# A change to a kernel

A Trainium2 kernel in raw Bass. Each change is traced through the code before it is run; then its result is given, and at the end why.

## The inputs

From the reference program:

~~~python
D_MODEL = 1024
BATCH = 1
SEQ = 512
DEPTH = 2
CHUNK = 64
Q_BLOCK = 128
N_HEADS = 8
QK_NOPE_DIM = 128
QK_ROPE_DIM = 64
V_HEAD_DIM = 128
Q_LORA_RANK = 512
KV_LORA_RANK = 256
ROPE_THETA = 10000.0
MAX_POS_OFFSET = 16384
CONV_WIDTH = 3
D_FF = ((8 * D_MODEL // 3 + 255) // 256) * 256
RMS_EPS = 1e-6
N_MLA_LAYERS = (DEPTH + 1) // 2
N_CONV_LAYERS = DEPTH // 2
MLA_IN_DIM = Q_LORA_RANK + KV_LORA_RANK + QK_ROPE_DIM
kernel_name = "hybrid_mla_shortconv_swiglu_trunk"
_drawn_inputs = setup_inputs
def setup_inputs(seed: int = 0) -> dict:
    key = jax.random.key(seed)
    ks = jax.random.split(key, 24)
    def w(k, shape, fan_in):
        return jax.random.normal(k, shape, jnp.float32) * (fan_in ** -0.5)
    def gain(k, shape):
        return 1.0 + 0.05 * jax.random.normal(k, shape, jnp.float32)
    x = jax.random.normal(ks[0], (BATCH, SEQ, D_MODEL), jnp.float32)
    offset = jax.random.randint(ks[1], (BATCH, 1), 0, MAX_POS_OFFSET, dtype=jnp.int32)
    positions = (offset + jnp.arange(SEQ, dtype=jnp.int32)[None, :]).astype(jnp.int32)
    L_a, L_b = N_MLA_LAYERS, N_CONV_LAYERS
    return {
        "x": x,
        "positions": positions,
        "mla_norm": gain(ks[2], (L_a, D_MODEL)),
        "mla_w_in": w(ks[3], (L_a, D_MODEL, MLA_IN_DIM), D_MODEL),
        "mla_g_cq": gain(ks[4], (L_a, Q_LORA_RANK)),
        "mla_g_ckv": gain(ks[5], (L_a, KV_LORA_RANK)),
        "mla_w_uq": w(ks[6], (L_a, Q_LORA_RANK, N_HEADS * (QK_NOPE_DIM + QK_ROPE_DIM)), Q_LORA_RANK),
        "mla_w_ukv": w(ks[7], (L_a, KV_LORA_RANK, N_HEADS * (QK_NOPE_DIM + V_HEAD_DIM)), KV_LORA_RANK),
        "mla_w_o": w(ks[8], (L_a, N_HEADS * V_HEAD_DIM, D_MODEL), N_HEADS * V_HEAD_DIM),
        "conv_norm": gain(ks[9], (L_b, D_MODEL)),
        "conv_w_in": w(ks[10], (L_b, D_MODEL, 3 * D_MODEL), D_MODEL),
        "conv_w": w(ks[11], (L_b, CONV_WIDTH, D_MODEL), CONV_WIDTH),
        "conv_w_out": w(ks[12], (L_b, D_MODEL, D_MODEL), D_MODEL),
        "ffn_norm": gain(ks[13], (DEPTH, D_MODEL)),
        "ffn_w_gate": w(ks[14], (DEPTH, D_MODEL, D_FF), D_MODEL),
        "ffn_w_up": w(ks[15], (DEPTH, D_MODEL, D_FF), D_MODEL),
        "ffn_w_down": w(ks[16], (DEPTH, D_FF, D_MODEL), D_FF),
        "final_norm": gain(ks[17], (D_MODEL,)),
    }
def setup_inputs(seed=0):
    import zlib
    import numpy as np
    out = dict(_drawn_inputs(seed))
    spreads = {}
    factors = {'mla_norm': 3.256,
     'mla_g_cq': 5.611,
     'mla_g_ckv': 3.639,
     'ffn_norm': 3.196,
     'conv_norm': 4.398}
    for name, (base, spread) in spreads.items():
        noise = np.random.default_rng([zlib.crc32(name.encode()), seed]).standard_normal(out[name].shape)
        drawn = base * np.exp(spread * noise) if base else spread * noise
        out[name] = __import__('jax').numpy.asarray(drawn.astype(out[name].dtype))
    for name, factor in factors.items():
        out[name] = (out[name] * factor).astype(out[name].dtype)
    return out
~~~

## The kernel

This version passes the check below. Parts that the changes do not touch are left out, as marked.

~~~python
from collections import Counter
from contextlib import ExitStack, contextmanager
import math
import numpy as np
import concourse.bass as bass
from concourse import mybir
F32 = mybir.dt.float32
F32R = mybir.dt.float32r
I32 = mybir.dt.int32
ALU = mybir.AluOpType
ACT = mybir.ActivationFunctionType
AX_X = mybir.AxisListType.X
ds = bass.ds
P = 128
SEQ = 512
TOK = SEQ // P
D = 1024
KD = D // P
HEADS, NOPE, ROPE, VDIM = 8, 128, 64, 128
QRANK, KVRANK = 512, 256
KQ, KKV = QRANK // P, KVRANK // P
D_FF = (8 * D // 3 + 255) // 256 * 256
KF = D_FF // P
CONV = 3
# ... lines 25 to 27 left out
SLOT = KD * 2 * P
PAIRS = HEADS // 2
DOWN_K = [range(0, 8), range(8, 16), range(16, KF)]
# ... lines 31 to 41 left out
FREQ, SIGN, HALF_PI, HEAD_MASK = N_VEC, N_VEC + 1, N_VEC + 2, N_VEC + 3
N_COLS = N_VEC + 5
# ... lines 44 to 47 left out
PT = [VV + TOK * 2 * VDIM, VV + TOK * 2 * VDIM + TOK * PT_STEP + P]
MASK_Q = PT[1] + TOK * PT_STEP + P
# ... lines 50 to 74 stand in the diff
X_PIECES = ((0, 1), (1, 2), (2, 4), (4, 6), (6, KD))
WARM_UP = 13
# ... lines 77 to 79 left out
W_O_BANKS, DOWN_BANKS, CONV_OUT_BANKS = ((4, 5), (2, 6)), ((4, 5), (6, 7)), ((0, 1), (2, 3))
GATE_BANK, UP_BANK = 4, 0
ROUND_USES = dict(b0=6, b1=3, b2=3, b3=3, b4=2, b5=2, b6=2, b7=4)
PROB = [[h * 1280 + x for x in (0, 128, 384, 768)] for h in range(2)]
def two_pi_parts():
    rest, parts = 2 * math.pi, []
# ... lines 86 to 91 left out
class Tally:
    def __init__(self):
        self.base, self.here, self.per, self.i = Counter(), Counter(), {}, None
    def add(self, name, k=1):
        self.here[name] += k
        return self.now(name)
    def now(self, name):
        n = self.base[name] + self.here[name]
        per = self.per.get(name, 0)
        return n if self.i is None or not per else self.i * per + n
    @contextmanager
    def loop(self, engine, rounds, **per):
        self.base, self.here = self.base + self.here, Counter()
        with engine.Fori(0, rounds) as i:
            self.per, self.i = per, i
            yield i
            assert dict(+self.here) == per, (dict(self.here), per)
        self.base += Counter({k: v * rounds for k, v in per.items()})
        self.here, self.per, self.i = Counter(), {}, None
# ... lines 111 to 116 left out
def build(nc, x, head_in, positions, weights_in, out):
    with ExitStack() as ctx:
        def sb(name, cols, dt=F32):
            return ctx.enter_context(nc.sbuf_tensor(name, [P, cols], dt))
        def sem(name):
            return ctx.enter_context(nc.semaphore(name))
        head = sb("head", -(-(N_COLS + KD * SEQ) // 16) * 16)
        vec, xT = head[:, 0:N_COLS], head[:, N_COLS:N_COLS + KD * SEQ]
        arena_at = nc.sbuf_base
        sb("arena", ARENA // 4)
        assert arena_at % 64 == 0 and nc.sbuf_base == arena_at + ARENA
# ... lines 128 to 134 stand in the diff
        inner, inner_lo = placed("inner", INNER_AT, KF * SEQ, F32), placed("inner_lo", INNER_AT, KF * SEQ)
        inner_hi = placed("inner_hi", INNER_HI_AT, KF * SEQ)
# ... lines 137 to 148 stand in the diff
        acc = sb("acc", SEQ)
        ident, ones = sb("ident", P), sb("ones", P)
        row_max, exp_bias, row_sum, row_inv = (placed(n, SOFTMAX_AT + 32 * i, 8, F32)
                                               for i, n in enumerate(("row_max", "exp_bias", "row_sum", "row_inv")))
        numbers = sb("numbers", 9 * TOK + 2)
        (token_rms, token_sum, x_scale, x_scale2, latent_sum, latent_rms, latent_scale, query_sum, query_scale) = (
            numbers[:, k * TOK:(k + 1) * TOK] for k in range(9))
# ... lines 156 to 162 stand in the diff
        x_tokens = [work[:, j % 3 * D:(j % 3 + 1) * D] for j in range(TOK)]
        query_squares = [acc[:, :], sq[:, :], work[:, 3 * SEQ:4 * SEQ], work[:, 4 * SEQ:5 * SEQ]]
# ... lines 165 to 175 left out
        def gain(name, m):
            return vec[:, ds(m + VEC[name], 1)] if not isinstance(m, int) else vec[:, VEC[name] + m:VEC[name] + m + 1]
# ... lines 178 to 196 left out
        drained = [sem(f"drained{b}") for b in range(8)]
        operand_ready = sem("operand_ready")
        hi_taken = sem("hi_taken")
        squared = sem("squared")
# ... lines 201 to 211 left out
        silu_done = sem("silu_done")
# ... lines 213 to 229 left out
        formed = [sem(f"formed{s}") for s in range(2)]
        sums_hi = [sem(f"sums_hi{s}") for s in range(2)]
# ... lines 232 to 238 stand in the diff
        block = ctx.enter_context(nc.Block())
        @block.sync
        def _(sp):
            T = Tally()
            def load_x(i):
                cols = slice(N_COLS + X_PIECES[i][0] * SEQ if i else 0, N_COLS + X_PIECES[i][1] * SEQ)
                sp.dma_start(head[:, cols], head_in[:, cols]).then_inc(x_loaded[i], 16)
# ... lines 246 to 249 left out
            def loads(c0, rounds, sizes):
                per = len(sizes)
# ... lines 252 to 293 left out
        def _(pool):
# ... lines 295 to 297 left out
            def do(instruction):
                instruction.then_inc(own, 1)
                n[0] += 1
                pool.wait_ge(own, n[0])
# ... lines 302 to 320 left out
            def split(s, n=SLOT):
                pool.wait_ge(hi_split[s], T.add(f"slot{s}") - 1)
                pool.tensor_tensor(w_lo[s][:, 0:n], raw[s][:, 0:n], w_hi[s][:, 0:n], ALU.subtract).then_inc(w_split[s], 1)
# ... lines 324 to 334 left out
        def _(pe):
            T = Tally()
            def open_bank(b):
                wait(pe, drained[b], T.add(f"b{b}") - 1)
            def taken(b):
                pe.wait_ge(drained[b], T.now(f"b{b}"))
            def product(o, lhs, rhs, start, stop):
                pe.matmul(o, lhs[0], rhs[0], start=start, stop=False, skip_group_check=True)
                pe.matmul(o, lhs[0], rhs[1], start=False, stop=False, skip_group_check=True)
                return pe.matmul(o, lhs[1], rhs[0], start=False, stop=stop, skip_group_check=True)
# ... lines 345 to 350 stand in the diff
                if first:
                    for b in banks:
                        open_bank(b)
# ... lines 354 to 360 stand in the diff
                                     first and n == 0, last and n == len(ks) - 1)
                return mm
            def stat(b, tiles):
                if tiles:
                    pe.wait_ge(squares_added, T.add("added", tiles))
                open_bank(b)
                pe.matmul(bank[b][:, :], ones[:, :], acc[:, :], start=True, stop=True).then_inc(stat_summed, 1)
# ... lines 368 to 407 left out
            made = KD
# ... lines 409 to 519 left out
            early, half = range(HEADS - 2), (HEADS - 2) // 2
# ... lines 521 to 542 left out
            def winograd(s, b0):
# ... lines 544 to 554 left out
                block_product(p, blocks, 1, X_B11, True).then_inc(product_done[1], 1)
                pe.wait_ge(sums_split[s], T.add(f"sums{s}"))
                block_product(q, block_sums, 0, X_T1, True).then_inc(product_done[5], 1)
                block_product(r, blocks, 2, X_B21, True).then_inc(product_done[2], 1)
                pe.wait_ge(product_copied, T.add("copied"))
                block_product(p, block_sums, 1, X_T2, False).then_inc(product_done[6], 1)
                pe.wait_ge(product_copied, T.add("copied"))
                block_product(q, block_sums, 2, X_B22, False).then_inc(product_done[3], 1)
                block_product(t, blocks, 3, X_T4, True)
# ... lines 564 to 577 stand in the diff
                with T.loop(pe, 2, slot0=3, slot1=3, b4=1, b5=1, b6=1, b7=1):
                    for c in range(6):
                        banks, ks = DOWN_BANKS[c // 3], DOWN_K[c % 3]
                        if c % 3 < 2:
                            chunk(c % 2, banks, INNER, ks, c % 3 == 0, False, ready=made if c < 3 else None)
                        else:
                            pe.wait_ge(w_split[c % 2], T.add(f"slot{c % 2}"))
                            for m, b in enumerate(banks):
                                for n, k in enumerate(ks):
                                    if c < 3 and m == 0:
                                        pe.wait_ge(operand_ready, made + k + 1)
# ... lines 589 to 591 left out
            made = ffn(made)
            for c in range(12):
                chunk(c % 2, [2 * (c % 3), 2 * (c % 3) + 1], A, ready=made if c == 0 else None)
                if c == 0:
                    stat(6, KD)
            made += KD
# ... lines 598 to 604 stand in the diff
            for m in range(KD // 2, KD):
                pe.wait_ge(weighted, m + 1)
# ... lines 607 to 611 left out
            pe.wait_ge(squares_added, T.add("added", KD))
# ... lines 613 to 619 left out
        def _(act):
            T = Tally()
            def split(s, n=SLOT):
                k = T.add(f"slot{s}")
                act.wait_ge(raw_loaded[s], (k - 1) * 16)
                act.wait_ge(chunk_done[s], k - 1)
                act.activation(w_hi[s][:, 0:n], raw[s][:, 0:n], ACT.Copy).then_inc(hi_split[s], 1)
# ... lines 627 to 629 left out
            def token_rms_of(b, width):
                act.wait_ge(stat_summed, T.add("stat"))
                act.activation(token_rms[:, :], bank[b][:, 0:TOK], ACT.Sqrt, bias=eps[:, 0:1], scale=1.0 / width).then_inc(drained[b], 1)
            def take(dst, src, scale=1.0):
                act.activation(dst, src, ACT.Copy, scale=scale).then_inc(hi_taken, 1)
            def square(src, dst, ring):
                if ring:
                    wait(act, squares_added, max(0, T.add("added") - ring))
                act.activation(dst, src, ACT.Square).then_inc(squared, 1)
# ... lines 639 to 647 stand in the diff
                        if m == m0:
                            act.wait_ge(x_loaded[i], 16)
                    take(tile(a_hi, m), tile(xT, m), gain("mla_norm", m))
            def first_split(i):
                act.wait_ge(piece_loaded[i], 16)
                act.activation(piece(w_hi, i), piece(raw, i), ACT.Copy).then_inc(piece_hi, 1)
# ... lines 654 to 707 left out
            for h in range(2):
                act.activation(tile(a_lo, KQ + KKV + h), tile(work, 2), ACT.Copy,
                               scale=vec[:, HEAD_MASK + h:HEAD_MASK + h + 1]).then_inc(key_ready, 1)
# ... lines 711 to 729 left out
            def exps(h):
                for qi in range(TOK):
                    act.wait_ge(max_ready, T.add("max"))
                    k, L = h * TOK + qi, (qi + 1) * P
                    act.activation(work[:, PROB[h][qi]:PROB[h][qi] + L], bank[qi][:, 0:L], ACT.Exp, bias=exp_bias[:, k:k + 1],
                                   scale=query_scale[:, qi:qi + 1], accum_out=row_sum[:, k:k + 1]).then_inc(drained[qi], 1)
# ... lines 736 to 774 left out
            split(1)
            exps(1)
            normalised(1)
# ... lines 778 to 798 stand in the diff
                act.wait_ge(chunk_done[s], k - 1)
                act.activation(block_hi[s][:, :], raw[s][:, :], ACT.Copy).then_inc(hi_split[s], 1)
            def sums_hi_of(s):
                act.activation(s_hi[s][:, :], sums, ACT.Copy).then_inc(sums_hi[s], 1)
            def copy(g, n):
                b = (GATE_BANK, UP_BANK)[g] + (n == 5)
                act.wait_ge(product_done[n], T.add(f"p{n}"))
                act.activation(copies[g][(1, 5, 6).index(n)], bank[b][:, 0:HT], ACT.Copy).then_inc(product_copied, 1)
            def copy_last(g):
                b = (GATE_BANK, UP_BANK)[g]
                act.wait_ge(drained[b + 2], T.add(f"b{b + 2}"))
                act.wait_ge(chunk_done[g], T.now(f"slot{g}"))
                act.activation(copies[g][0], bank[b][:, 0:HT], ACT.Copy).then_inc(drained[b], 1)
# ... lines 812 to 828 stand in the diff
                blocks_hi(0)
# ... lines 830 to 879 stand in the diff
                    for b in range(2):
                        act.wait_ge(drained[4 + b], T.add(f"b{4 + b}"))
                        act.activation(tile(work, 2 + b), tile(work, 4 + b), ACT.Copy,
                                       scale=tap(CONV - 1, c // 3 * 2 + b)).then_inc(taps_started, 1)
                split(c % 2)
# ... lines 885 to 891 stand in the diff
            for j in range(TOK):
                act.wait_ge(tokens_turned, j + 1)
                act.activation(y_half(j, 1), bank[j][:, :], ACT.Copy, scale=query_scale[:, j:j + 1]).then_inc(right_ready, 1)
        @block.vector
        def _(v):
            T = Tally()
            def do(instruction):
                instruction.then_inc(step, 1)
                T.add("step")
            def settle():
                v.wait_ge(step, T.now("step"))
            def drain(b, instruction):
                instruction.then_inc(drained[b], 1)
                T.add(f"b{b}")
            def ready(instruction):
                instruction.then_inc(operand_ready, 1)
                T.add("operand")
            def all_ready():
                v.wait_ge(operand_ready, T.now("operand"))
            def landed(*banks):
                for b in banks:
                    v.wait_ge(drained[b], T.now(f"b{b}"))
            def done(s):
                v.wait_ge(chunk_done[s], T.now(f"slot{s}"))
            def split(s, n=SLOT):
                v.wait_ge(hi_split[s], T.add(f"slot{s}") - 1)
                v.tensor_tensor(w_lo[s][:, 0:n], raw[s][:, 0:n], w_hi[s][:, 0:n], ALU.subtract).then_inc(w_split[s], 1)
# ... lines 919 to 930 stand in the diff
                do(v.memset(acc[:, :], 0.0))
                settle()
            def add_squares(buffers):
                for buf in buffers:
                    wait(v, squares_added, T.now("added"))
                    v.wait_ge(squared, T.add("squared"))
                    T.add("added")
                    v.tensor_tensor(acc[:, :], acc[:, :], buf, ALU.add).then_inc(squares_added, 1)
            def inverse_rms(b):
                v.wait_ge(rms_done, T.add("rms"))
                drain(b, v.reciprocal(rstd[:, :], bank[b][:, :]))
                landed(b)
            def scaled(m, b):
# ... lines 944 to 1050 left out
            def rotary_queries():
                taken()
                taken()
                rest = sq[:, :]
# ... lines 1055 to 1130 left out
            turned(0, range(TOK))
            turned(1, range(TOK))
# ... lines 1133 to 1152 stand in the diff
                a21, a11, a12, a22 = blocks
                v.wait_ge(raw_loaded[s], T.now(f"slot{s}") * 16)
                wait(v, sums_split[1 - s], T.now(f"sums{1 - s}"))
                do(v.tensor_tensor(s1, a21, a22, ALU.add))
                settle()
                do(v.tensor_tensor(s2, s1, a11, ALU.subtract))
                do(v.tensor_tensor(a21, a11, a21, ALU.subtract))
                settle()
                v.tensor_tensor(s4, a12, s2, ALU.subtract).then_inc(formed[s], 1)
            def forms_split(s):
                v.wait_ge(hi_split[s], T.add(f"slot{s}") - 1)
# ... lines 1164 to 1223 stand in the diff
                b = (GATE_BANK, UP_BANK)[g] + 2
                drain(b, v.tensor_tensor(dst(0, 0), bank[b][:, 0:HT], copies[g][0], ALU.add))
            def top_right(g, dst):
                v.wait_ge(product_copied, T.add("copied", 2))
                v.wait_ge(product_done[3], T.add("p3"))
                b = (GATE_BANK, UP_BANK)[g] + 1
                drain(b, v.tensor_tensor(dst(0, 1), bank[b][:, 0:HT], copies[g][2], ALU.add))
# ... lines 1231 to 1236 left out
            def inner_product(f, m, banks):
                landed(*banks)
                v.wait_ge(silu_done, T.add("silu"))
                t = at(inner, f + m)
                v.tensor_tensor(t, t, tile(work, 3 + m), ALU.mult).then_inc(inner_ready, 1)
                T.add("inner")
            def winograd_round(f, last=False):
                def up_half(m, half):
                    return inner[:, ds(f * SEQ + (m * SEQ + half * HT), HT)]
                forms_split(1)
                top_left(0, gate_half)
# ... lines 1248 to 1254 stand in the diff
                    forms_split(0)
                top_left(1, up_half)
                if last:
                    inner_rests(range(2))
                else:
                    forms(1)
# ... lines 1261 to 1267 stand in the diff
                for b in range(2):
                    do(v.tensor_copy(at(u_hi, f + b), tile(work, w + b)))
                settle()
                for b in range(2):
                    ready(lo(at(u_lo, f + b), tile(work, w + b), at(u_hi, f + b)))
            def inner_rests(ms):
# ... lines 1274 to 1288 stand in the diff
                    for m in ms:
                        v.tensor_scalar(final_x(m), tile(xT, m), gain("final_norm", m), None, ALU.mult).then_inc(weighted, 1)
                def down_round(m, last):
                    for c in range(6):
                        if c % 3 == 2:
# ... lines 1294 to 1312 stand in the diff
                            v.wait_ge(w_split[c % 2], T.now(f"slot{c % 2}"))
                        if last and c == 2:
                            weigh(range(KD // 2))
# ... lines 1316 to 1338 stand in the diff
                done(c % 2)
                if c == 0:
                    inverse_rms(6)
# ... lines 1342 to 1364 left out
                for b in range(2):
                    do(v.tensor_tensor(B[b], B[b], y[b], ALU.mult))
# ... lines 1367 to 1374 stand in the diff
            for j in range(TOK):
                v.wait_ge(tokens_turned, TOK + j + 1)
                v.tensor_scalar(y_half(j, 0), bank[TOK + j][:, :], query_scale[:, j:j + 1], None, ALU.mult).then_inc(left_ready, 1)
def columns(w, cols):
    return w.reshape(-1, P, w.shape[1])[:, :, cols].transpose(1, 0, 2).reshape(P, -1)
def block_order(chunk):
    a = chunk.reshape(P, K_PAIRS, 2, 2, P)
    return np.concatenate([a[:, :, k, m].reshape(P, -1) for k, m in ((0, 1), (0, 0), (1, 0), (1, 1))], axis=1)
def weight_stream(w):
# ... lines 1384 to 1391 left out
    def pair(weight, h, parts):
# ... lines 1393 to 1399 left out
    for layer in range(2):
        if layer == 1:
# ... lines 1402 to 1404 left out
            for m in range(KD // 2):
                yield columns(w["conv_w_out"][0], span(m * 2 * P))
# ... lines 1407 to 1413 stand in the diff
def kernel(**inputs):
    import concourse.bacc as bacc
# ... lines 1416 to 1419 left out
    for c, chunk in enumerate(chunks):
# ... lines 1421 to 1438 left out
    result = run_bass_kernel_spmd(nc, [arrays], core_ids=[0])
    return result.results[0]["out"][None]
~~~

## The check

Each version is built for the chip and then run in the instruction-level simulator with its race detector on. The run must end, and the outputs must be finite and agree with the reference within bounds. A version can fail by a data race, a semaphore race, a deadlock, NaN or inf, wrong values, a read of memory that it has not written, or a refusal by the build. The simulator fills memory that was never written with NaN and refuses most reads of bytes that still belong to an earlier tile. The race detector takes semaphore waits and drains, with what follows from them, as order. Queue order serves between TensorE's matmuls and transposes, except in the row-tile case below; on another engine it does not order a compute instruction's write after an earlier compute instruction's read, whatever the distance. It also counts as data races, when nothing orders them, two engines on one PSUM bank and 32-partition quadrant, reads included; two matmuls from different row tiles of one tiling mode into one bank and quadrant; and two Pool instructions in which different Q7 cores both read or both write the same 16 partitions, the cores being counted from each operand's start partition. A wait on an engine's compute instruction covers its earlier compute instructions. Most reads of SBUF or PSUM bytes last written under another tensor's name are refused, padding included.

## Change 1, to the kernel above

~~~diff
--- before.py
+++ after.py
@@ -50,25 +50,24 @@
 MASK_K = MASK_Q + P
 MID_TILES = (MASK_K + P) // SEQ
 CKV = (HEADS - KKV) * SEQ
-PLAIN_ROUNDS = 3
 K_PAIRS = KD // 2
 HT = SEQ // 2
 BLOCK = K_PAIRS * P
-X_B11, X_B21, X_B22, X_T1, X_T2, X_T3, X_T4, X_FORMS = range(8)
+X_B11, X_B12, X_B21, X_B22, X_T1, X_T2, X_T3, X_T4, X_FORMS = range(9)
 X_PAIR = X_FORMS * HT
 TILE_BYTES = SEQ * 4
 PHASE = 256
-SUMS_AT = [32, 6 * TILE_BYTES + 32]
-FORMS_AT = 12 * TILE_BYTES + 64
-INNER_AT = 40 * TILE_BYTES + PHASE
-BLOCK_OFF = 32 // 4
-INNER_HI_AT = 0
-FFN_IN_AT = INNER_AT + 2 * PLAIN_ROUNDS * TILE_BYTES
-MIXER_IN_AT = KF * TILE_BYTES
-CONV_AT = HEAD_OUT_AT = (0, KD * TILE_BYTES)
-SIN_AT, SQ_AT, SOFTMAX_AT = 16 * TILE_BYTES, 17 * TILE_BYTES, 18 * TILE_BYTES
-MID_AT = [(38 + i * MID_TILES) * TILE_BYTES for i in range(2)]
-ARENA = (38 + 2 * MID_TILES) * TILE_BYTES
+PLACE = 32
+SUMS_AT = [0, 6 * TILE_BYTES]
+FORMS_AT = 12 * TILE_BYTES + PLACE
+INNER_AT = FORMS_AT + 2 * K_PAIRS * X_PAIR * 4
+INNER_HI_AT = PLACE
+HELD = 5
+MIXER_IN_AT = 2 * MID_TILES * TILE_BYTES + PLACE
+MID_AT = [i * MID_TILES * TILE_BYTES + PLACE for i in range(2)]
+CONV_AT = HEAD_OUT_AT = (INNER_AT, INNER_AT + KD * TILE_BYTES)
+SIN_AT, SQ_AT, SOFTMAX_AT = (INNER_AT + (2 * KD + i) * TILE_BYTES for i in range(3))
+ARENA = INNER_AT + KF * TILE_BYTES
 PI_BELOW = 3.1415925
 ROUND = 1.5 * 2.0 ** 23
 FIRST_PIECES = ((0, 0, 256), (0, 256, 512), (0, 512, 1024), (0, 1024, 2048), (1, 0, KR_N))
@@ -128,7 +127,6 @@
         def placed(name, at, cols, dt=F32R):
             return nc.alloc_sbuf_tensor_at(name, [P, cols], dt, offset=arena_at + at)
         a_hi, a_lo = (placed(n, MIXER_IN_AT + i * KD * TILE_BYTES, KD * SEQ) for i, n in enumerate(("a_hi", "a_lo")))
-        f_hi, f_lo = (placed(n, FFN_IN_AT + i * KD * TILE_BYTES, KD * SEQ) for i, n in enumerate(("f_hi", "f_lo")))
         mid_hi, mid_lo = (placed(n, at, MID_TILES * SEQ) for n, at in zip(("mid_hi", "mid_lo"), MID_AT))
         oo_hi, oo_lo = (placed(n, at, HEADS * SEQ) for n, at in zip(("oo_hi", "oo_lo"), HEAD_OUT_AT))
         u_hi, u_lo = (placed(n, at, KD * SEQ) for n, at in zip(("u_hi", "u_lo"), CONV_AT))
@@ -137,12 +135,12 @@
         x_hi, x_lo = (placed(n, FORMS_AT + i * K_PAIRS * X_PAIR * 4, K_PAIRS * X_PAIR) for i, n in enumerate(("x_hi", "x_lo")))
         s_hi, s_lo = ([placed(f"{n}{s}", SUMS_AT[s] + i * 3 * BLOCK * 4, 3 * BLOCK) for s in range(2)]
                       for i, n in enumerate(("s_hi", "s_lo")))
-        x_form = [placed(f"x_form{i}", SUMS_AT[i], X_PAIR + HT, F32) for i in range(2)]
+        x_form = [placed(f"x_form{i}", SUMS_AT[i], X_PAIR, F32) for i in range(2)]
         sin, sq = placed("sin", SIN_AT, SEQ, F32), placed("sq", SQ_AT, SEQ, F32)
         raw = [sb(f"raw{s}", SLOT) for s in range(2)]
-        split_slots = [sb(f"split{s}", 2 * SLOT + (PHASE // 4, 2 * BLOCK_OFF)[s], F32R) for s in range(2)]
-        w_hi, w_lo = ([t[:, i * SLOT:(i + 1) * SLOT] for t in split_slots] for i in range(2))
-        block_hi, block_lo = ([t[:, BLOCK_OFF + i * SLOT:BLOCK_OFF + (i + 1) * SLOT] for t in split_slots] for i in range(2))
+        split_slots = [sb(f"split{s}", 2 * SLOT + (PHASE, PLACE)[s] // 4, F32R) for s in range(2)]
+        block_hi, block_lo = ([t[:, i * SLOT:(i + 1) * SLOT] for t in split_slots] for i in range(2))
+        w_hi, w_lo = ([t[:, PLACE // 4 + i * SLOT:PLACE // 4 + (i + 1) * SLOT] for t in split_slots] for i in range(2))
         work = sb("work", 6 * SEQ)
         cos = sb("cos", SEQ)
         rstd = sb("rstd", SEQ)
@@ -156,7 +154,7 @@
         eps, act_scratch = numbers[:, 9 * TOK:9 * TOK + 1], numbers[:, 9 * TOK + 1:9 * TOK + 2]
         bank = [ctx.enter_context(nc.psum_tensor(f"bank{b}", [P, SEQ], F32)) for b in range(8)]
         A, MID, HEAD_OUT = (a_hi, a_lo), (mid_hi, mid_lo), (oo_hi, oo_lo)
-        FFN_IN, CONV_IN, INNER, X = (f_hi, f_lo), (u_hi, u_lo), (inner_hi, inner_lo), (x_hi, x_lo)
+        CONV_IN, INNER, X = (u_hi, u_lo), (inner_hi, inner_lo), (x_hi, x_lo)
         LATENT = tuple(t[:, CKV:CKV + KKV * SEQ] for t in HEAD_OUT)
         def tile(t, m, n=SEQ):
             return t[:, m * SEQ:m * SEQ + n]
@@ -232,7 +230,8 @@
         sums_split = [sem(f"sums_split{s}") for s in range(2)]
         product_done = {n: sem(f"product{n}_done") for n in (1, 2, 3, 5, 6)}
         product_copied = sem("product_copied")
-        x_formed, x_hi_made, x_split = sem("x_formed"), sem("x_hi_made"), sem("x_split")
+        x_scaled, x_formed, x_hi_made, x_split = sem("x_scaled"), sem("x_formed"), sem("x_hi_made"), sem("x_split")
+        gate_scaled, result_added = sem("gate_scaled"), sem("result_added")
         inner_ready = sem("inner_ready")
         step = sem("step")
         own = sem("own")
@@ -345,6 +344,9 @@
             def slot(s, c0):
                 return w_hi[s][:, c0:c0 + P], w_lo[s][:, c0:c0 + P]
             def operand(buf, k):
+                if buf is X:
+                    c = k // 2 * X_PAIR + k % 2 * SEQ
+                    return x_hi[:, c:c + SEQ], x_lo[:, c:c + SEQ]
                 return tile(buf[0], k), tile(buf[1], k)
             def chunk(s, banks, buf, ks=range(KD), first=True, last=True, ready=None, n0=0):
                 pe.wait_ge(w_split[s], T.add(f"slot{s}"))
@@ -354,7 +356,9 @@
                 k_tiles(s, banks, buf, ks, first, last, ready, n0).then_inc(chunk_done[s], 1)
             def k_tiles(s, banks, buf, ks, first, last, ready=None, n0=0):
                 for n, k in enumerate(ks):
-                    if ready is not None:
+                    if ready is not None and buf is X:
+                        pe.wait_ge(x_split, ready + k // 2 * 2 + 1)
+                    elif ready is not None:
                         pe.wait_ge(operand_ready, ready + k + 1)
                     for m, b in enumerate(banks):
                         mm = product(bank[b][:, :], slot(s, ((n0 + n) * len(banks) + m) * P), operand(buf, k),
@@ -564,14 +568,11 @@
                 pe.wait_ge(product_copied, T.add("copied"))
                 block_product(p, blocks, 0, X_T3, False).then_inc(chunk_done[s], 1)
             def ffn(made):
-                for f in range(PLAIN_ROUNDS):
-                    chunk(0, [0, 1], FFN_IN, ready=None if f else made)
-                    if f == 0:
-                        stat(4, KD)
-                    chunk(1, [2, 3], FFN_IN)
-                made += KD
-                pe.wait_ge(x_split, T.add("x", K_PAIRS))
-                with T.loop(pe, KF // 2 - PLAIN_ROUNDS, slot0=1, slot1=1, sums0=1, sums1=1, copied=6,
+                chunk(0, [0, 1], X, ready=T.now("x"))
+                stat(4, KD)
+                chunk(1, [2, 3], X)
+                pe.wait_ge(x_split, T.add("x", 2 * K_PAIRS))
+                with T.loop(pe, KF // 2 - 1, slot0=1, slot1=1, sums0=1, sums1=1, copied=6,
                             b0=1, b1=1, b2=1, b3=1, b4=1, b5=1, b6=1, b7=1):
                     winograd(0, GATE_BANK)
                     winograd(1, UP_BANK)
@@ -598,7 +599,6 @@
             with T.loop(pe, 2, slot0=1, slot1=1, b0=1, b1=1, b2=1, b3=1):
                 for s in range(2):
                     chunk(s, CONV_OUT_BANKS[s], CONV_IN, ready=made)
-            made += KD
             made = ffn(made)
             for j in range(TOK):
                 open_bank(j)
@@ -639,9 +639,6 @@
             def banks_used(uses):
                 for b, n in uses.items():
                     T.add(b, n)
-            def square_drained(b, src, dst, ring):
-                act.wait_ge(drained[b], T.add(f"b{b}"))
-                square(src, dst, ring)
             def take_x(ms):
                 for m in ms:
                     for i, (m0, _) in enumerate(X_PIECES):
@@ -778,21 +775,45 @@
             turned(0, range(TOK))
             turned(1, range(TOK))
             banks_used(dict(b0=6, b1=2, b2=2, b3=3, b6=1, b7=4))
-            def residuals(banks, per, sizes, last=False):
+            def residuals(banks, per, sizes, last=False, norm=None):
                 chunks = KD // 2 * per
                 for c in range(chunks):
-                    pair = c // per
+                    pair, s = c // per, c % 2
+                    if norm:
+                        x_operands(pair, banks[pair % len(banks)], norm, lambda: split(s, sizes[0]))
+                        continue
                     if not last or c < chunks - 2:
-                        split(c % 2, sizes[c % len(sizes)])
+                        split(s, sizes[c % len(sizes)])
                     if c % per == per - 1:
                         for h, b in enumerate(banks[pair % len(banks)]):
-                            square_drained(b, tile(xT, 2 * pair + h), tile(work, 4 + h), 2)
-            def silu(m, b):
-                act.wait_ge(drained[b], T.add(f"b{b}"))
+                            act.wait_ge(result_added, T.add("result"))
+                            T.add(f"b{b}")
+                            square(tile(xT, 2 * pair + h), tile(work, 4 + h), 2)
+            def x_operands(k, banks, norm, split_next):
+                buf, half = x_form[k % 2], X_PAIR // 2
+                def part_hi(n):
+                    cols = slice(k * X_PAIR + n * half, k * X_PAIR + (n + 1) * half)
+                    act.activation(x_hi[:, cols], buf[:, n * half:(n + 1) * half], ACT.Copy).then_inc(x_hi_made, 1)
+                if k == 0:
+                    split_next()
+                if k > 1:
+                    act.wait_ge(x_split, T.now("x") + 2 * (k - 1))
+                for h, b in enumerate(banks):
+                    act.wait_ge(drained[b], T.add(f"b{b}"))
+                    act.activation(tile(buf, h), tile(xT, 2 * k + h), ACT.Copy, scale=gain(norm, 2 * k + h)).then_inc(x_scaled, 1)
+                act.wait_ge(x_scaled, T.add("scaled", 2))
+                part_hi(0)
+                for h in range(2):
+                    square(tile(xT, 2 * k + h), tile(work, 4 + h), 2)
+                if k > 0:
+                    split_next()
+                act.wait_ge(x_formed, T.add("formed_x"))
+                part_hi(1)
+                if k == K_PAIRS - 1:
+                    T.add("x", 2 * K_PAIRS)
+            def silu(m):
+                act.wait_ge(gate_scaled, T.add("gated"))
                 act.activation(tile(work, 3 + m), tile(work, 3 + m), ACT.Silu).then_inc(silu_done, 1)
-            def x_hi_of(k):
-                act.wait_ge(x_formed, T.add("x"))
-                act.activation(x_hi[:, k * X_PAIR:(k + 1) * X_PAIR], x_form[k % 2][:, 0:X_PAIR], ACT.Copy).then_inc(x_hi_made, 1)
             def blocks_hi(s):
                 k = T.add(f"slot{s}")
                 act.wait_ge(formed[s], T.add(f"formed{s}"))
@@ -812,17 +833,19 @@
                 T.add(f"b{b}")
             def inner_his(ms, ready):
                 for m in ms:
-                    if m >= 2 * PLAIN_ROUNDS:
-                        act.wait_ge(inner_ready, ready + m + 1)
+                    if m > 1:
+                        act.wait_ge(inner_ready, ready + m - 1)
                     take(tile(inner_hi, m), tile(inner, m))
             def gate(copy_first=False):
                 if copy_first:
                     copy(0, 1)
+                    copy(0, 5)
                 blocks_hi(1)
                 if not copy_first:
                     copy(0, 1)
                 sums_hi_of(1)
-                copy(0, 5)
+                if not copy_first:
+                    copy(0, 5)
                 copy(0, 6)
                 copy_last(0)
             def up():
@@ -830,50 +853,42 @@
                 copy(1, 1)
                 sums_hi_of(0)
                 copy(1, 5)
-                silu(0, GATE_BANK + 1)
-                silu(1, GATE_BANK + 3)
+                silu(0)
+                silu(1)
                 copy(1, 6)
                 copy_last(1)
             def ffn(layer):
                 idle_sqrt()
                 rms(4, D)
-                for f in range(PLAIN_ROUNDS):
-                    if f < PLAIN_ROUNDS - 1:
-                        split(0)
-                    act.wait_ge(drained[1], T.add("b1"))
-                    for m in range(2):
-                        act.activation(tile(work, 3 + m), tile(work, 3 + m), ACT.Silu).then_inc(silu_done, 1)
-                    if f < PLAIN_ROUNDS - 1:
-                        x_hi_of(2 * f)
-                        split(1)
-                        x_hi_of(2 * f + 1)
-                    else:
-                        blocks_hi(0)
-                        sums_hi_of(0)
-                banks_used(dict(b0=PLAIN_ROUNDS, b2=PLAIN_ROUNDS, b3=PLAIN_ROUNDS, b4=1))
-                rest = KF // 2 - PLAIN_ROUNDS
+                blocks_hi(0)
+                sums_hi_of(0)
+                act.wait_ge(drained[1], T.add("b1"))
+                for m in range(2):
+                    act.activation(tile(work, 3 + m), tile(work, 3 + m), ACT.Silu).then_inc(silu_done, 1)
+                banks_used(dict(b0=1, b2=1, b3=1, b4=1))
+                rest = KF // 2 - 1
                 gate(copy_first=True)
                 up()
-                with T.loop(act, rest - 2, slot0=1, slot1=1, formed0=1, formed1=1, p1=2, p5=2, p6=2, b0=1, b2=1, b4=1, b5=1, b6=1, b7=1):
+                with T.loop(act, rest - 2, slot0=1, slot1=1, formed0=1, formed1=1, p1=2, p5=2, p6=2, gated=2, b0=1, b2=1, b4=1, b6=1):
                     gate()
                     up()
                 gate()
                 split(0)
                 copy(1, 1)
                 copy(1, 5)
-                silu(0, GATE_BANK + 1)
-                silu(1, GATE_BANK + 3)
-                ready = layer * (KF - 2 * PLAIN_ROUNDS) - 2 * PLAIN_ROUNDS
+                silu(0)
+                silu(1)
+                ready = layer * (KF - 2)
                 inner_his(range(2), ready)
                 copy(1, 6)
-                inner_his(range(2, 6), ready)
+                inner_his(range(2, HELD), ready)
                 copy_last(1)
-                inner_his(range(6, 12), ready)
+                inner_his(range(HELD, 12), ready)
                 split(1)
                 inner_his(range(12, KF), ready)
-                banks_used({f"b{UP_BANK + b}": rest for b in (1, 3)})
+                banks_used({f"b{b}": rest for g in (GATE_BANK, UP_BANK) for b in (g + 1, g + 3)})
                 residuals(DOWN_BANKS, 3, DOWN_AHEAD, layer == 1)
-            residuals(W_O_BANKS, 1, [SLOT])
+            residuals(W_O_BANKS, 1, [SLOT], norm="ffn_norm0")
             ffn(0)
             for c in range(12):
                 if c % 3 == 2:
@@ -885,7 +900,7 @@
                 if c == 0:
                     rms(6, D)
             banks_used(dict(b0=4, b1=4, b2=4, b3=4, b6=1))
-            residuals(CONV_OUT_BANKS, 1, [SLOT])
+            residuals(CONV_OUT_BANKS, 1, [SLOT], norm="ffn_norm1")
             ffn(1)
             token_rms_of(7, D)
             act.wait_ge(token_scaled, 1)
@@ -919,12 +934,11 @@
             def at(t, m):
                 return t[:, ds(m * SEQ, SEQ)]
             def normed(name, ms):
-                hi, rest = A if name == "conv_norm" else FFN_IN
                 for m in ms:
-                    do(v.tensor_scalar(at(hi, m), at(xT, m), gain(name, m), None, ALU.mult))
+                    do(v.tensor_scalar(at(a_hi, m), at(xT, m), gain(name, m), None, ALU.mult))
                 settle()
                 for m in ms:
-                    ready(v.scalar_tensor_tensor(at(rest, m), at(xT, m), gain(name, m), at(hi, m).bitcast(F32),
+                    ready(v.scalar_tensor_tensor(at(a_lo, m), at(xT, m), gain(name, m), at(a_hi, m).bitcast(F32),
                                                  ALU.mult, ALU.subtract))
             def clear_acc():
                 wait(v, squares_added, T.now("added"))
@@ -1133,20 +1147,48 @@
             heads((HEADS - 2) * SEQ)
             def add_result(b, m):
                 drain(b, v.tensor_tensor(at(xT, m), bank[b][:, :], at(xT, m), ALU.add))
-            def next_operands(banks, ms, name):
-                landed(*banks)
+            def add_scaled(b, m):
+                t = tile(work, b % 2)
+                drain(b, v.tensor_tensor(t, bank[b][:, :], rstd[:, :], ALU.mult))
+                landed(b)
+                v.tensor_tensor(at(xT, m), t, at(xT, m), ALU.add).then_inc(result_added, 1)
+                T.add("result")
+            def added():
+                v.wait_ge(result_added, T.now("result"))
+            def next_operands(ms, name):
+                added()
                 if name:
                     normed(name, ms)
                 add_squares([tile(work, 4), tile(work, 5)])
-            def conv_out():
-                with T.loop(v, 2, slot0=1, slot1=1, b0=1, b1=1, b2=1, b3=1, step=4, squared=4, added=4, operand=4) as i:
-                    for s in range(2):
-                        banks, ms = (2 * s, 2 * s + 1), [i * 4 + (2 * s + k) for k in range(2)]
-                        done(s)
-                        for b, m in zip(banks, ms):
-                            add_result(b, m)
-                        next_operands(banks, ms, "ffn_norm1")
-                        split(s)
+            def x_forms(k):
+                buf = x_form[k % 2]
+                b11, b12, b21, b22, t1, t2, t3, t4 = (buf[:, n * HT:(n + 1) * HT] for n in range(X_FORMS))
+                v.wait_ge(x_scaled, T.add("scaled", 2))
+                do(v.tensor_tensor(t1, b12, b11, ALU.subtract))
+                do(v.tensor_tensor(t3, b22, b12, ALU.subtract))
+                settle()
+                do(v.tensor_tensor(t2, b22, t1, ALU.subtract))
+                settle()
+                v.tensor_tensor(t4, b21, t2, ALU.subtract).then_inc(x_formed, 1)
+            def x_rest_of(k, n):
+                half = X_PAIR // 2
+                cols, own = slice(k * X_PAIR + n * half, k * X_PAIR + (n + 1) * half), slice(n * half, (n + 1) * half)
+                v.wait_ge(x_hi_made, T.add("x"))
+                v.tensor_tensor(x_lo[:, cols], x_form[k % 2][:, own], x_hi[:, cols], ALU.subtract).then_inc(x_split, 1)
+            def mixer_out(all_banks):
+                for c in range(K_PAIRS):
+                    banks = all_banks[c % 2]
+                    done(c % 2)
+                    for h, b in enumerate(banks):
+                        add_result(b, 2 * c + h)
+                    if c == 0:
+                        split(0)
+                    x_forms(c)
+                    x_rest_of(c, 0)
+                    add_squares([tile(work, 4), tile(work, 5)])
+                    if c > 0:
+                        split(c % 2)
+                    x_rest_of(c, 1)
             def forms(s):
                 blocks = [raw[s][:, k * BLOCK:(k + 1) * BLOCK] for k in range(4)]
                 s1, s2, s4 = (sums[:, k * BLOCK:(k + 1) * BLOCK] for k in range(3))
@@ -1164,60 +1206,23 @@
                 v.tensor_tensor(block_lo[s][:, :], raw[s][:, :], block_hi[s][:, :], ALU.subtract).then_inc(w_split[s], 1)
                 v.wait_ge(sums_hi[s], T.add(f"sums{s}"))
                 v.tensor_tensor(s_lo[s][:, :], sums, s_hi[s][:, :], ALU.subtract).then_inc(sums_split[s], 1)
-            def x_forms(name, k):
-                buf = x_form[k % 2]
-                def form(n):
-                    return buf[:, n * HT:(n + 1) * HT]
-                b11, b21, b22, t1, t2, t3, t4, b12 = (form(n) for n in range(X_FORMS + 1))
-                halves = buf[:, :].rearrange("p (n c) -> p n c", c=HT)[:, 0:X_FORMS + 1:X_FORMS, :]
-                if k > 1:
-                    v.wait_ge(x_split, T.now("x") - 1)
-                do(v.scalar_tensor_tensor(halves, tile(xT, 2 * k).rearrange("p (n c) -> p n c", c=HT), gain(name, 2 * k),
-                                          rstd[:, :].rearrange("p (n c) -> p n c", c=HT), ALU.mult, ALU.mult))
-                do(v.scalar_tensor_tensor(buf[:, X_B21 * HT:(X_B22 + 1) * HT], tile(xT, 2 * k + 1), gain(name, 2 * k + 1),
-                                          rstd[:, :], ALU.mult, ALU.mult))
-                settle()
-                do(v.tensor_tensor(t1, b12, b11, ALU.subtract))
-                do(v.tensor_tensor(t3, b22, b12, ALU.subtract))
-                settle()
-                do(v.tensor_tensor(t2, b22, t1, ALU.subtract))
-                settle()
-                v.tensor_tensor(t4, b21, t2, ALU.subtract).then_inc(x_formed, 1)
-            def x_forms_split(k):
-                v.wait_ge(x_hi_made, T.add("x"))
-                cols = slice(k * X_PAIR, (k + 1) * X_PAIR)
-                v.tensor_tensor(x_lo[:, cols], x_form[k % 2][:, 0:X_PAIR], x_hi[:, cols], ALU.subtract).then_inc(x_split, 1)
-            def plain_round(f, name):
+            def plain_round():
+                forms(0)
                 done(0)
-                all_ready()
-                if f == 0:
-                    inverse_rms(4)
-                landed(2, 3)
+                inverse_rms(4)
                 scaled(3, 0)
                 scaled(4, 1)
-                if f > 0:
-                    x_forms_split(2 * f - 1)
-                if f < PLAIN_ROUNDS - 1:
-                    split(0)
-                    x_forms(name, 2 * f)
-                else:
-                    forms(0)
+                forms_split(0)
+                forms(1)
+                done(1)
                 for b in range(2):
                     v.wait_ge(silu_done, T.add("silu"))
-                    do(v.tensor_tensor(tile(work, 3 + b), tile(work, 3 + b), rstd[:, :], ALU.mult))
-                settle()
-                if f == PLAIN_ROUNDS - 1:
-                    forms_split(0)
-                    forms(1)
-                done(1)
-                for b in range(2):
-                    drain(2 + b, v.tensor_tensor(tile(inner, 2 * f + b), bank[2 + b][:, :], tile(work, 3 + b), ALU.mult))
-                if f == PLAIN_ROUNDS - 1:
-                    landed(2, 3)
-                else:
-                    x_forms_split(2 * f)
-                    split(1)
-                    x_forms(name, 2 * f + 1)
+                    drain(2 + b, v.tensor_tensor(tile(inner, b), bank[2 + b][:, :], tile(work, 3 + b), ALU.mult))
+                landed(2, 3)
+            def gate_times_rms(m, banks):
+                landed(*banks)
+                t = tile(work, 3 + m)
+                v.tensor_tensor(t, t, rstd[:, :], ALU.mult).then_inc(gate_scaled, 1)
             def top_left(g, dst):
                 v.wait_ge(product_copied, T.add("copied"))
                 v.wait_ge(product_done[2], T.add("p2"))
@@ -1248,7 +1253,9 @@
                 if not last:
                     forms(0)
                 top_right(0, gate_half)
+                gate_times_rms(0, (GATE_BANK + 1, GATE_BANK + 2))
                 bottom(0, gate_half)
+                gate_times_rms(1, (GATE_BANK + 3,))
                 if last:
                     split(0)
                 else:
@@ -1261,7 +1268,7 @@
                 top_right(1, up_half)
                 inner_product(f, 0, (UP_BANK + 1, UP_BANK + 2))
                 if last:
-                    inner_rests(range(2, 6))
+                    inner_rests(range(2, HELD))
                 bottom(1, up_half)
                 inner_product(f, 1, (UP_BANK + 3,))
             def inner_operands(f, w):
@@ -1274,15 +1281,14 @@
                 for m in ms:
                     taken()
                     ready(lo(tile(inner_lo, m), tile(inner, m), tile(inner_hi, m)))
-            def ffn(norm, name):
-                for f in range(PLAIN_ROUNDS):
-                    plain_round(f, norm)
-                with T.loop(v, KF // 2 - PLAIN_ROUNDS - 1, slot0=1, slot1=1, sums0=1, sums1=1, copied=6, p2=2, p3=2, silu=2,
+            def ffn(name):
+                plain_round()
+                with T.loop(v, KF // 2 - 2, slot0=1, slot1=1, sums0=1, sums1=1, copied=6, p2=2, p3=2, silu=2,
                             inner=2, step=8, b0=1, b1=1, b2=1, b3=1, b4=1, b5=1, b6=1, b7=1) as i:
-                    winograd_round(i * 2 + 2 * PLAIN_ROUNDS)
+                    winograd_round(i * 2 + 2)
                 winograd_round(KF - 2, last=True)
                 clear_acc()
-                inner_rests(range(6, 12))
+                inner_rests(range(HELD, 12))
                 split(1)
                 inner_rests(range(12, KF))
                 def weigh(ms):
@@ -1294,19 +1300,19 @@
                             pair = c // 3
                             banks, ms = DOWN_BANKS[pair], [m + (2 * pair + k) for k in range(2)]
                             v.wait_ge(tile_summed, T.add("summed"))
-                            add_result(banks[0], ms[0])
+                            add_scaled(banks[0], ms[0])
                             if last and pair == 1:
-                                landed(banks[0])
+                                added()
                                 weigh([ms[0]])
                                 add_squares([tile(work, 4)])
                             done(c % 2)
-                            add_result(banks[1], ms[1])
+                            add_scaled(banks[1], ms[1])
                             if last and pair == 1:
-                                landed(banks[1])
+                                added()
                                 weigh([ms[1]])
                                 add_squares([tile(work, 5)])
                             else:
-                                next_operands(banks, ms, name)
+                                next_operands(ms, name)
                         if not (last and c >= 4):
                             split(c % 2, DOWN_AHEAD[c])
                         if last and c in (2, 3):
@@ -1316,23 +1322,14 @@
                         if last and c == 3:
                             weigh(range(KD // 2, KD - 2))
                 if name:
-                    with T.loop(v, 2, slot0=3, slot1=3, summed=2, b4=1, b5=1, b6=1, b7=1, step=4, squared=4, added=4, operand=4) as i:
+                    with T.loop(v, 2, slot0=3, slot1=3, summed=2, result=4, b4=1, b5=1, b6=1, b7=1, step=4, squared=4, added=4, operand=4) as i:
                         down_round(i * 4, False)
                 else:
                     down_round(0, False)
                     down_round(4, True)
             clear_acc()
-            for c in range(4):
-                banks, ms = W_O_BANKS[c % 2], (2 * c, 2 * c + 1)
-                done(c % 2)
-                for b, m in zip(banks, ms):
-                    add_result(b, m)
-                if c == 0:
-                    split(0)
-                next_operands(banks, ms, "ffn_norm0")
-                if c > 0:
-                    split(c % 2)
-            ffn("ffn_norm0", "conv_norm")
+            mixer_out(W_O_BANKS)
+            ffn("conv_norm")
             for c in range(12):
                 m, part = c // 3 * 2, c % 3
                 all_ready()
@@ -1367,8 +1364,8 @@
                 settle()
                 inner_operands(m, 0)
                 split(c % 2)
-            conv_out()
-            ffn("ffn_norm1", None)
+            mixer_out(CONV_OUT_BANKS)
+            ffn(None)
             v.wait_ge(drained[7], T.add("b7"))
             v.reciprocal(query_scale[:, :], token_rms[:, :]).then_inc(token_scaled, 1)
             v.wait_ge(token_scaled, 1)
@@ -1407,7 +1404,7 @@
         for f in range(KF // 2):
             for part in ("ffn_w_gate", "ffn_w_up"):
                 chunk = columns(w[part][layer], span(f * 2 * P))
-                yield chunk if f < PLAIN_ROUNDS else block_order(chunk)
+                yield block_order(chunk) if f else chunk
         for m in range(KD // 2):
             for ks in DOWN_K:
                 yield columns(w["ffn_w_down"][layer][ks[0] * P:(ks[-1] + 1) * P], span(m * 2 * P))
~~~

### Trace

1. Hunks in order.
- Constants: X forms become eight with X_B12 added; `PLAIN_ROUNDS` goes; SUMS_AT, FORMS_AT, INNER_AT, INNER_HI_AT, MIXER_IN_AT, MID_AT, CONV_AT, SIN/SQ/SOFTMAX and ARENA move; HELD = 5.
- Buffers: f_hi/f_lo go; x_form is X_PAIR wide; w_* and block_* exchange offsets in split_slots.
- Semaphores x_scaled, gate_scaled, result_added are added.
- PE: operand(X), k_tiles waits on x_split, ffn has one plain round.
- ACT: residuals/x_operands, silu on gate_scaled, inner_his, gate order, ffn.
- DVE: add_scaled, x_forms, x_rest_of, mixer_out, plain_round, gate_times_rms, inner_rests, down_round.
- Host: the first round of gate/up is plain order.

2. Layout, bytes. HT = 256, X_FORMS = 8, X_PAIR = 2048 columns = 8192 B. With range(9) unpacked over nine names, `X_FORMS` = 8. SUMS_AT = 0 and 12288; s_hi/s_lo each 3·512·4 = 6144 B, so a set fills 12288 and both end at 24576. FORMS_AT = 24608. x_hi/x_lo take 4·8192 = 32768 each, ending at 90144 = INNER_AT. KF = 2816/128 = 22 (8·1024//3 = 2730, rounded to 2816). inner takes 45056, ending at 135200 = ARENA. inner_hi at 32, ending 45088; inner_lo shares INNER_AT with inner. The old arena was (38+2·MID_TILES) tiles; MID_TILES rests on omitted lines, so its total cannot be formed.

3. Alignment. ARENA = 135200 = 64·2112.5. The sb helper passes ARENA // 4 = 33800 columns, and the printed check is `assert arena_at % 64 == 0 and nc.sbuf_base == arena_at + ARENA`. Does the allocator pad 135200? It is a multiple of 32 (4225·32). The head is rounded to 16 columns, 64 B, yet the old split1 had 2·SLOT+16 columns, and the row buffers are 8 columns or 32 B in softmax. `numbers` has 38 columns = 152 B. The old ARENA was a multiple of 2048 and gives no granule. The new split1 has 2·SLOT+8 columns, also a multiple of 32 B. The code plainly uses 32 as PLACE, and head's 64 rounding serves the arena_at assertion; 32 B padding fits all. No printed line shows a coarser granule.

4. Mixer overlap. MID_TILES: MASK_K+P over SEQ. mid_hi at 32, mid_lo after it, a_hi at 2·MID_TILES·2048+32, a_hi plus a_lo 16 tiles. HEAD_OUT at INNER_AT for 16 tiles, then sin, sq, softmax tiles 16 to 18, inside 22. For a_lo to end below INNER_AT: 90144−32 = 90112 = 44 tiles, so 2·MID_TILES ≤ 28, MID_TILES ≤ 14. VV and PT are partly omitted, yet `PHASE`-like strides fit: the 44-tile exact fill suggests 14. The lines are left out, so nothing is concluded.

5. x operands during the mixer output. x_form0 at bytes 0–8192, x_form1 at 12288–20480, x_hi from 24608. W_o's moving operand is HEAD_OUT at INNER_AT or above; not overlapped. Bytes below hold mid and a tiles. ACT's first write of x_form follows `act.wait_ge(drained[b], ...)` of DVE's add_result(0), which follows `done(0)`, the first W_o chunk on PE, whose queue covers all earlier PE reads. ACT's and DVE's own earlier accesses of mid: DVE's are covered by the drain; ACT's own writes of a_lo or mid on its queue precede oo which PE used. Pool's use of mid, if any, is on omitted lines. For conv, x operands overlap a (the mixer input), read by PE before; CONV_IN is at INNER_AT. Closed likewise.

6. x_operands(k=0): split(0), wait drained banks 4,5, scale into tiles 0 and 1 of buf: columns 0–1023 = B11,B12,B21,B22, matching operand(X): c = k//2·2048 + k%2·512. part_hi(0) after `x_scaled`. T.add("scaled",2) gives 2, 4, ... . DVE x_forms waits the same. t4 raises x_formed; t1..t3 are settled by step except t2 settle precedes t4. ACT part_hi(1) reads t1..t4; x_formed's wait on t4 covers earlier DVE instructions. x_rest_of waits x_hi_made T.add("x") = 1,2 for k = 0, so 2k+1, 2k+2. x_split gets 8 in all; DVE's "x" tally is for x_hi_made at 8 per layer. ACT at k = 2 waits x_split ≥ base + 2, meaning k = 0's two rests; at k = 3, base+4. That covers PE-free buffers x_form and DVE reads. ACT's part_hi reads of x_form[0] at k = 0 precede x_hi_made, which DVE waited before x_split: ordered.

7. Does the order deadlock? DVE mixer_out c = 0: done(0), add_result, split(0), x_forms(0), x_rest_of(0,0), add_squares, x_rest_of(0,1). `split(0)` needs ACT hi_split(0) from split_next at k = 0, which occurs first and waits chunk_done[0]. Good. c = 1: x_forms(1), rest, squares, split(1), rest; ACT's order: scale, part_hi(0), squares, split(1), part_hi(1). Matches. ACT's `split(s, sizes[0])` lambda takes s at call time inside the same iteration: fine. Square ring 2: `squares_added ≥ added − 2` matches add_squares after squared.

8. Hazard: ACT's square into work tile 4/5 and DVE's accumulations pair per c. add_result writes xT[2c+h] drained, read by ACT. rstd is not used by x forms now; the gain alone is applied, and rstd is applied to gate and result. Is algebra right? gate: scaled(3,0) presumably bank·rstd; silu; up·silu lacks one rstd for up, which add_scaled restores at the output: result = bank·rstd. rstd is per-token (column) and work tiles are features by tokens, so it commutes through down. Consistent.

9. rstd lifetime: plain_round's inverse_rms(4) sets it; add_scaled reads through down. The next inverse_rms(6) in conv follows on DVE after; write after the earlier DVE reads by the same engine. Reads by `v.tensor_tensor(t, bank, rstd)` are followed by landed(b). For gate_times_rms, inner_product waits silu, which follows. Closed.

10. add_scaled: t = tile(work, b%2). Banks (4,5),(6,7), so work 0 and 1. Next write to work 0, pair 1, comes after `v.wait_ge(result_added...)` in next_operands → added(). In the last down_round, added() follows each. Within a pair b%2 differs. But conv uses work afterward behind added(). Who else holds work 0,1 at down? The copies (omitted) sit perhaps in work; top_left reads finish with drains landed in the same round. Last round's copies: `bottom` and `top_right` raise drained[4..7/0..3]; inner_product's landed covers up banks 1,2,3 and top_left via queue completion. "A wait on an engine's compute instruction covers its earlier compute instructions", so safe; ACT writes of copies precede product_copied or, in `copy_last`, drained.

11. ACT residuals in ffn: waits result_added T.add = 1,2,..., reading xT. T.add("b") counts the bank. Across layers result continues to 16. DVE loop result=4 with 2 rounds: each round pairs 0,1 × 2 = 4. step=4: normed does 2 per pair, two pairs, 4; the add_scaled uses no step. operand=4. Good. add_scaled's RAW on t closed by landed(b). In next_operands normed reads xT after added().

12. Winograd gate: `gate_times_rms(0, (5, 6))` after top_right; landed uses T.now. gate_half tiles are work 3,4. Then silu waits gate_scaled 1,2 per round; gated=2 in the ACT loop. ACT dropped b5, b7 in the loop and adds via banks_used: rest each for 5,7,1,3. rest = 10: first gate/up 1, loop 8, last 1 = 10. Good. DVE's step=8 unchanged: two forms × 3 dos = 6 in printed forms plus two elsewhere; s1,s2,a21 are three, so 6, and 2 from omitted lines; unchanged. DVE loop count KF//2 − 2 = 9, f = 2..18, then f = 20; PE loop 10 rounds. Consistent.

13. PE counts: chunk_done slot0, slot1 once for the plain round. Plain round: DVE forms(0) first: needs raw slot 0 second load: raw_loaded ≥ T.now("slot0")·16. T.now on DVE after split(0) of round 0's chunk: the count convention is `T.add−1` for the loads, so T.now = index of the next chunk. `forms(0)` writes sums (omitted), and a21 in raw[0] in place. Raw is readable: split(0) by ACT and DVE is done. ACT's blocks_hi(0) waits formed and chunk_done[0] ≥ k−1: the plain chunk. sums_hi_of(0) then writes s_hi0 at bytes 0–6144, overlapping x_form0: last read by DVE x_rest_of(2,1) and ACT, before formed[0]. Ordered.
For s_hi1 at 12288: x_form1 read by x_rest_of(3,1), before formed[1]. Good. w offsets: block_hi writes over w_hi slot 0 after chunk_done. Names: block_hi occupies the 0..SLOT, w_hi is 8 columns later, same tensor name split.

14. inner_hi at 32..45088 overlaps s (0–24576) and x_hi (24608–57376). ACT begins inner_his(0,1) after silu(1) of the last round. s_hi1/s_lo1 at 12288–24576 and s0 at 0–12288. inner_hi tile m occupies 32+2048m. Tiles 0–4 end at 10272: in s0 only, released when gate's winograd(0) finishes: ACT waited drained/chunk_done[0] in copy_last(0) and split(0). HELD = 5 keeps m=5 (10272–12320), which crosses into s1, until after copy_last(1), which waits `chunk_done[1]`. That matches. x_hi is read by PE until chunk_done[1]; tile 12+ (24608) follows. Pool-free. Closed.

15. inner_lo shares inner's bytes: lo(inner_lo m) reads inner, hi, and writes in place; as before. inner_rests(range(2)), then (2,HELD), then (HELD,12). inner_his index: inner_ready ≥ ready+m−1 with m=2 → 1 for layer 0: the first Winograd tile counts 1. KF−2 = 20 per layer. Good. m = 0,1 come from plain_round's drains with landed on DVE; ACT's ordering: forms later plus formed semaphore waits cover it. In-place inner_lo of earlier layer read by PE down; new layer writes follow done.

16. CONV_IN at INNER_AT shares with inner for ffn(1): plain_round writes inner tiles 0,1 after done(1). PE finished CONV_OUT by queue order. Names differ: u_hi bytes overwritten by inner first. HEAD_OUT the same. sin/sq/softmax are at INNER_AT+16..18 tiles, used by the mixer only; sq also in query_squares. `rest = sq[:, :]` is mixer use.
x_T's final outputs on omitted `final_x` lie on an unseen buffer.

17. PE ffn: `chunk(0,[0,1],X,ready=T.now("x"))`: k_tiles waits x_split ≥ base + k//2·2+1, first half only. T.add("x", 8) later. In layer 1 base = 8. `made` drops KD for FFN_IN: after W_o, operand_ready count has no ffn_norm entries, since x_rest_of signals x_split. First ffn receives `made = KD`-derived value on partly omitted lines; ffn's inner wait is made+k+1 and made += KF presumably follows. DVE operands: ffn_norm 8 removed twice, PE += KD removed twice: inside ffn each call and outside `made += KD` after conv out. That is three sites: ffn's removed `made += KD` runs twice, and the outer one once. Was the outer for CONV_IN's 8 u operands? Sequence: ffn → KF; conv_norm: c loop ready=made, then made += KD (conv_norm's 8); CONV_OUT with ready=made for u (8); then old made += KD accounts for u; then ffn's += KD for ffn_norm1.

18. So at layer 1 the new PE `made` omits u's eight operand increments, since inner_operands still calls `ready(lo(at(u_lo...` for eight tiles. In ffn(1) the down product then waits operand_ready ≥ made+k+1, eight too low: inner k = 0..7's waits are already met by u's increments, and k = 8 waits for inner 0. PE could read inner_lo k before DVE writes it: a race unless other waits cover it. Chunk c=0 needs w_split[0], whose DVE split(0) in the last round precedes inner_rests(range(2)) and `inner_rests(range(HELD,12))`. So after winograd's end, PE chunk 0 runs over k = 0..7 with tiles 5..7 written by inner_rests(HELD,12) after that, unordered. The same in chunk 2, needing k up to 21 ready: w_split comes later. Did the count escape elsewhere, an omitted `made +=` just before the conv chunks? The printed lines after conv show `made += KD` after the c loop and the deleted one after CONV_OUT, contiguous, so nothing fills it.

19. Finding weighed. One alternative: the first removed KD belongs to ffn_norm0 and the outer one to u; DVE still emits u. In the loop, the PE wait value for CONV_OUT is made + k + 1 per tile, so u is counted there and nowhere after. The detector sees PE reading inner_hi/inner_lo tiles 5–7 at ffn(1) without an ordering wait: ACT's take and DVE's lo for those tiles follow the split(0) that PE waits on. The wait on operand_ready is satisfied early by stale increments. This is met on every schedule as an unordered pair. The forecast is a data race; reading inner_hi bytes still under s_hi/x_hi names is the nearby alternative, G, and wrong values come after.

Verdict before the run: it fails with a data race (chance of passing: 7 in 100).

### Result

The version failed with a data race.

~~~text
RaceCondition: Single-core race (core 0)
READ(inner_lo_58) without proper synchronization with prior op WRITE(inner_lo_58) which is DVE instruction #1006, but this READ is only synchronized with DVE instructions through #1004.
Prior Instruction I-5830 : DVE TensorTensor wait:S[hi_taken]>=102 out=[dt.float32r@inner_lo_58_set:[[11264, 128], [1, 512]]] in=[dt.float32@inner_57_set:[[11264, 128], [1, 512]], dt.float32r@inner_hi_59_set:[[11264, 128], [1, 512]]] op=AluOpType.subtract  update:S[operand_ready]++1
Current Instruction I-3132 :  PE Matmult out=[dt.float32@bank4_set:[[512, 128], [1, 512]]] in=[dt.float32r@inner_lo_58_set:[[11264, 128], [1, 512]], dt.float32r@split0_set+8:[[4160, 128], [1, 128]]] start_tensor_calc=False stop_tensor_calc=False tile_size=(128, 128) tile_position=(0, 0) 
~~~

## Trying a fix

Step 18 found this fault. DVE #1006 is the `inner_rests` write of `inner_lo` tile 0; #1004 fits the last round's `split(0)`, one `top_left` earlier. PE I-3132 passed `operand_ready` on the eight increments uncounted after CONV_OUT. The PE count needs them back.

~~~diff
--- before.py
+++ after.py
@@ -600,4 +600,5 @@
                 for s in range(2):
                     chunk(s, CONV_OUT_BANKS[s], CONV_IN, ready=made)
+            made += KD
             made = ffn(made)
             for j in range(TOK):
~~~

With the eight `u_lo` increments counted again, the down product of the second layer waits for `inner_lo` tile k itself. DVE raises exactly that many, because `x_rest_of` signals `x_split` instead, so no wait becomes unreachable. The first layer's count never included them and stays right. The remaining risk is a fault in the second down projection or the output tail, such as `final_x` on a left-out line, which the race hid. Chance of passing: 88 in 100.

The patched version passed the check.

The pass confirms that the second ffn's down product now waits for each inner tile's own increment; the patched version was not run on a chip. It cures the fault and keeps the rest of the change. The same pass also clears the output tail that the forecast held open, as far as the check goes.

## Why change 1 failed

The deciding rule comes from the code: a wait for at least a count on a shared running semaphore that is raised by 1 each time must count every increment that is ordered neither after the wait nor after the increments it is meant to wait for. Before the change, the `made += KD` after CONV_OUT counted the u tiles, so each inner wait in the second ffn named its own tile. A chip would be harmed too: the Trainium skill's overview says the engines synchronize only through semaphores, so PE could multiply unsplit inner bytes.

The trace in hindsight. The forecast was right. Steps 17 and 18 decided it: the dropped KD and the eight u increments.

Step 17, "That is three sites": two deleted lines, executed three times.

Step 18, "The same in chunk 2": false. The `w_split[0]` increment that this chunk waits for comes from the `split(0)` at c = 0 of `down_round`, after `inner_rests(range(12, KF))`, so all 22 tiles are covered. The further exposure is chunk 1, tiles 12 to 15.

Steps 18 and 19 name tiles 5 to 7 as the exposed ones; all of tiles 0 to 7 are written after the `split(0)` that chunk 0 waits for, and the message names tile 0.

Step 10, "`bottom` and `top_right` raise drained[4..7/0..3]": false. `top_left` raises `drained[b + 2]`, and ACT's `copy_last` raises `drained[4]` and `drained[0]`.

Steps 3 and 4 rested on unseen padding and MID_TILES; the patched version's pass settles both for the check.

To carry over. When a change removes some signals from a shared running semaphore count, match each deleted addition to the waiter's count to the increments that really stopped; one that still fires but is no longer counted can make later waits pass early.
